# A change to a kernel

A Trainium2 kernel in raw Bass. Each change is traced through the code before it is run; then its result is given, and at the end why.

## The inputs

From the reference program:

~~~python
D_MODEL = 2048
BATCH = 1
SEQ = 256
DEPTH = 1
GRID_W = 64
D_ATTN = D_MODEL // 2
HEAD_DIM = 128
N_ATTN_HEADS = D_ATTN // HEAD_DIM
WIN_R = 8
WIN_C = 16
D_REC = D_MODEL - D_ATTN
REC_BLOCKS = 8
REC_BLOCK_W = D_REC // REC_BLOCKS
CONV_W = 4
C_RG = 8.0
D_IN_PROJ = 3 * D_ATTN + 2 * D_REC
D_FF = -(-8 * D_MODEL // (3 * 256)) * 256
D_PLE = 256
EPS = 1e-6
NEG_INF = -1e9
A_HEADS = D_MODEL // (2 * HEAD_DIM)
A_WIDTH = A_HEADS * HEAD_DIM
DILATED_PAIRS = ((128, 1), (512, 4), (2048, 16))
BLK = 128
ROPE_THETA = 500000.0
A_ROT_DIM = HEAD_DIM // 4
B_HEADS = D_MODEL // (2 * HEAD_DIM)
MLA_Q_RANK = D_MODEL // 4
MLA_KV_RANK = D_MODEL // 4
MLA_NOPE = 128
MLA_ROPE = 64
MLA_V = 128
B_WIDTH = B_HEADS * MLA_V
MIX_WIDTH = A_WIDTH + B_WIDTH
IN_SPLITS = [A_WIDTH, 2 * A_WIDTH, 3 * A_WIDTH, 3 * A_WIDTH + MLA_Q_RANK,
             3 * A_WIDTH + MLA_Q_RANK + MLA_KV_RANK]
IN_COLS = 3 * A_WIDTH + MLA_Q_RANK + MLA_KV_RANK + MLA_ROPE
PEER_HEADS = 8
PEER_N_KEYS = 128
def setup_inputs(seed=0):
    out = dict(first_inputs(seed))
    for name, value in second_inputs(seed + 1).items():
        if name != "x":
            out[name + "_2"] = value
    return out
def setup_inputs(seed=0):
    import zlib
    import numpy as np
    out = dict(_drawn_inputs(seed))
    spreads = {}
    factors = {'b_rg_a': 8.0, 'b_rg_i': 6.383, 'g_ple_pre': 3.607}
    for name, (base, spread) in spreads.items():
        noise = np.random.default_rng([zlib.crc32(name.encode()), seed]).standard_normal(out[name].shape)
        drawn = base * np.exp(spread * noise) if base else spread * noise
        out[name] = __import__('jax').numpy.asarray(drawn.astype(out[name].dtype))
    for name, factor in factors.items():
        out[name] = (out[name] * factor).astype(out[name].dtype)
    return out
~~~

## The kernel

This version passes the check below. Parts that the changes do not touch are left out, as marked.

~~~python
from contextlib import ExitStack, contextmanager
import numpy as np
import concourse.bass as bass
from concourse import mybir
ALU = mybir.AluOpType
ACT = mybir.ActivationFunctionType
AXX = mybir.AxisListType.X
F32 = mybir.dt.float32
F32R = mybir.dt.float32r
I32 = mybir.dt.int32
U32 = mybir.dt.uint32
P = 128
S = 256
T = S // P
D = 2048
KD = D // P
# ... lines 17 to 19 left out
GRID_W, ROWS = 64, S // 64
WIN_R, WIN_C = 8, 16
# ... lines 22 to 24 left out
KF = FF // P
# ... lines 26 to 28 left out
LAT = 512
# ... lines 30 to 33 left out
NEXP = NKEY * NKEY
NEB = NEXP // P
RAW = 4
PARTS = 4
WOVEN = 48
# ... lines 39 to 41 left out
BAND = 512
CH = 2048
SLOTS = 8
DOWN = KF
HID_Q = KF // 4
ADA_W = 512
ADA_G = 6 * D // ADA_W
ADA_EARLY = 1
ADA_DOWN = ADA_EARLY + KF // 4
ADA_FFN = ADA_DOWN + 7
ADA_U = ADA_FFN + 1
ADA_U_FIRST = WOVEN
ADA_U_STEPS = (ADA_G - ADA_U) * KD
DOWN_ADA = (ADA_FFN - ADA_DOWN) * KD
def down_ada(m):
    return range(max(m - 3, 0) * DOWN_ADA // (DOWN - 3), max(m - 2, 0) * DOWN_ADA // (DOWN - 3))
def down_ada_loads(m):
    def at(i):
        return max(0, 3 + -(-(2 * i - 6) * (DOWN - 3) // DOWN_ADA))
    return [i for i in range(2, DOWN_ADA // 2) if at(i) == m]
def down_ada_ends(g):
    return next(m for m in range(DOWN) if (g - ADA_DOWN + 1) * KD <= down_ada(m).stop)
ADA_SLOTS = 8
# ... lines 65 to 72 left out
N_IN = 40
# ... lines 74 to 91 left out
def build_program(nc, io):
    PLAN, N_CHUNKS = stream_plan()
    with ExitStack() as ctx:
        place = {}
        def sb(name, shape, dt=F32):
            place[name] = -(-nc.sbuf_base // 32) * 32
            return ctx.enter_context(nc.sbuf_tensor(name, shape, dt))
        def rounded(name, over, first, words):
            return nc.alloc_sbuf_tensor_at(name, [P, words], F32R, offset=place[over] + 4 * first)
        sems = {}
        def sem(name):
            if name not in sems:
                sems[name] = ctx.enter_context(nc.semaphore(name))
            return sems[name]
        ring = sb("ring", [P, SLOTS * CH])
        resid = sb("resid", [P, T, D])
        nat = sb("nat", [P, T, D])
        xT = sb("xT", [P, KD, S])
        aux = sb("aux", [P, 2, D])
        big = sb("big", [P, KF * S])
# ... lines 112 to 118 stand in the diff
        modc = sb("modc", [P, 2, KD])
        ssq = sb("ssq", [P, T, 4])
        st = sb("st", [P, 32])
        stats = sb("stats", [P, T, 4, 6])
        mv = sb("mv", [P, T, 2])
        sp = sb("sp", [P, 4, 2 * RB])
        mxs = sb("mxs", [P, 2, 2 * T])
        den = sb("den", [P, 2, 2 * T])
# ... lines 127 to 148 left out
        bias1 = misc[:, 0:NH * 6 * GRID_W].rearrange("p (h r c) -> p h r c", h=NH, r=6)
        rg_w = misc[:, 3072:3072 + 32 * P].rearrange("p (z g b c) -> p z g b c", z=2, g=2, b=RB)
        scratch1 = misc[:, 3072:5120]
# ... lines 152 to 157 stand in the diff
        dot_sum = misc[:, 6656:7168].rearrange("p (b s) -> p b s", b=2)
        rotT = misc[:, 4096:4096 + 9 * S].rearrange("p (h s) -> p h s", h=9)
        rope_scr = misc[:, 4096:4096 + 4 * 288]
        scratch2 = misc[:, 4096:4096 + 1536]
        scratch3 = misc[:, 0:1536]
        heads_sq = misc[:, 6656:7168].rearrange("p (b s) -> p b s", b=2)
        subk = misc[:, 6400:6656].rearrange("p (a k) -> p a k", a=2)
        qb = misc[:, 0:2 * S].rearrange("p (b s) -> p b s", b=2)
# ... lines 166 to 186 left out
        ada_acc_u = auxf[:, 0:ADA_W]
        mod_rows_u = auxf[:, ADA_W:ADA_W + D]
        def beside(name, over, lo_over, lo_first):
            gap = (place[lo_over] - place[over]) // 4 + lo_first
            both = rounded(name, over, 0, gap + KD * S)
            hi = both[:, 0:KD * S].rearrange("p (k s) -> p k s", k=KD)
            lo = both[:, gap:gap + KD * S].rearrange("p (k s) -> p k s", k=KD)
            def pair(k):
                at = both[:, k * S:(k + 1) * S]
# ... lines 196 to 234 left out
        weight_dram = nc.dram_tensor("weight_dram", [P, NEB * S], F32).ap()
        ple_dram = nc.dram_tensor("ple_dram", [P, T * D], F32).ap()
        gelu_dram = nc.dram_tensor("gelu_dram", [P, NEB * S], F32).ap()
        mod_dram = nc.dram_tensor("mod_dram", [6, D], F32).ap()
        ada_loaded = [sem(f"ada_loaded{i}") for i in range(ADA_SLOTS // 2)]
        multiplied = sem("multiplied")
        taken = sem("taken")
        for n in ("x_in", "cols_in", "consts_in", "bias_in", "rg_in", "bias_masked", "dve_step", "act_step",
# ... lines 243 to 249 stand in the diff
                  "score_out", "out_ready", "out_done", "sk_in", "mixed_out", "iota_done",
                  "topk_exp_in", "topk_exp_out", "modc_ready", "softplus_in", "softplus_exp",
# ... lines 252 to 268 left out
        def wait_multiplied(eng, phase, j, it=0, per=0):
# ... lines 270 to 276 left out
        def ada_bank(g):
            return bank[0 if isinstance(g, int) and ADA_DOWN - 1 <= g < ADA_DOWN + 3 else 4]
        def wait_bank(pe, phase, o, it=0, per=0):
# ... lines 280 to 282 left out
        def loop(eng, n):
            return eng.Fori(0, n)
        class Steps:
# ... lines 286 to 297 left out
            def loop(self, n, per):
                with self.eng.Fori(0, n) as it:
                    start, self.off = self.n, it * per
                    yield it
                    assert self.n == start + per, (self.n - start, per)
                self.off = 0
                self.n = start + n * per
# ... lines 305 to 412 left out
        class PacedDVE:
# ... lines 414 to 418 left out
            def biased(self, h):
# ... lines 420 to 434 left out
                v.tensor_scalar(mxs[:, h % 2, T:2 * T], mxs[:, h % 2, 0:T], -1.0, None, ALU.mult).then_inc(
# ... lines 436 to 448 left out
            def low(self, h):
                v, kind, steps, g = self.v, self.kind, self.steps, self.off + h
                v.wait_ge(sem(f"{kind}_sq"), g + 1)
                if self.sums:
                    sq, total, done = self.sums
                    if h:
                        i = v.tensor_tensor(total, sq(0) if h == 1 else total, sq(h), ALU.add)
                        if h == NH - 1:
                            i.then_inc(done, 1)
                        else:
                            steps.link(i)
                v.scalar_tensor_tensor(out=self.lo[:, h, :], in0=bank[7][:, 0:S],
                                       scalar=self.gain_of(h), in1=self.hi[:, h, :].bitcast(F32), op0=ALU.mult,
                                       op1=ALU.subtract).then_inc(sem(f"{kind}_lo"), 1)
        class PacedACT:
# ... lines 464 to 483 left out
            def out(self, h):
# ... lines 485 to 487 left out
                a.activation(self.hi[:, h, :], ps, ACT.Copy, scale=self.gain_of(h)).then_inc(sem(f"{kind}_hi"), 1)
# ... lines 489 to 492 left out
        def split_turn_hi(a, name, n, hi, scale):
            for k in range(n):
                a.wait_ge(sem("x_turned"), TURN_AT[name] + k + 1)
                a.activation(hi[:, k, :], bank[4 + k % 4][:, 0:S], ACT.Copy, scale=scale(k)).then_inc(
# ... lines 497 to 508 left out
        def mod_lo(v, steps, name, k, hi, lo):
# ... lines 510 to 515 left out
            v.tensor_tensor(lo[:, k, :], pT[:, k % 2, :], hi[:, k, :].bitcast(F32), ALU.subtract).then_inc(
                sem("x_lo_out"), 1)
        def split_turn_lo(v, name, n, hi, lo, scale):
            for k in range(n):
                v.wait_ge(sem("x_hi_out"), TURN_AT[name] + k + 1)
                v.scalar_tensor_tensor(out=lo[:, k, :], in0=bank[4 + k % 4][:, 0:S], scalar=scale(k),
                                       in1=hi[:, k, :].bitcast(F32), op0=ALU.mult, op1=ALU.subtract).then_inc(
# ... lines 523 to 525 left out
        def _(sp_):
# ... lines 527 to 530 left out
            def ada_load(j, g, ada_to=ada_ring):
                s = 2 * j % ADA_SLOTS
                sp_.wait_ge(sem("ada_used"), KD * g + 2 * j + 2)
# ... lines 534 to 548 left out
            sp_.wait_ge(sem("ada_used"), ADA_SLOTS)
# ... lines 550 to 617 left out
            sp_.wait_ge(sem("mod_ready"), ADA_G)
# ... lines 619 to 628 left out
        def _(pe):
            pe.wait_ge(sem("pT_in"), 16)
            def pproj_panel(c):
# ... lines 632 to 634 left out
                for t in range(T):
                    for k in range(2):
                        at = (c % 2) * 2 * BAND + k * BAND
# ... lines 638 to 647 left out
            pe.wait_ge(sem("ones_set"), 1)
# ... lines 649 to 705 left out
            def wout_chunk(n, halves=range(T), between=None):
# ... lines 707 to 712 left out
                hi, lo = ((heads1_hi, heads1_lo), (rec1_hi, rec1_lo))[part]
                return moving_chunk(n, lambda t: wout_bank(2 * (i // 2) + t), of_half(hi, 4 * q),
                                    of_half(lo, 4 * q), q == 0, q == 1, halves, between)
            def mean(part):
                pe.wait_ge(sem("heads_summed"), part + 1)
                for t in range(T):
# ... lines 719 to 728 stand in the diff
            pe.wait_ge(sem("at1_lo"), NH)
            for n in range(N_IN + 1, N_IN + 13):
                if n == N_IN + 8:
                    pe.wait_ge(sem("rec_lo_out"), RB)
                wout_chunk(n).then_inc(multiplied, 1)
                if n in (N_IN + 2, N_IN + 5):
                    mean((n - N_IN) // 5)
            for n in range(N_IN + 13, N_IN + 16):
# ... lines 737 to 778 left out
            pe.wait_ge(sem("mod_ready"), ADA_DOWN - 1)
            def down_chunk(m, halves=range(T), between=None):
                half, q, c = m // (2 * HID_Q), m // 2 % HID_Q, 2 * (m // (2 * HID_Q)) + m % 2
                high_first = m == DOWN - 1 and 0 in halves
                if 0 in halves:
                    pe.wait_ge(sem("hi_ready" if high_first else "lo_ready"), SPLIT_DOWN + m + 1)
                    pe.wait_ge(sem("hid_ready"), half * HID_Q + q + 1)
                    if q == 0 and half:
                        pe.wait_ge(sem("mod_ready"), ADA_DOWN + 3)
# ... lines 788 to 802 left out
            def down_sums(m):
                if m == 2:
# ... lines 805 to 811 stand in the diff
            for m in range(DOWN - 3):
                down_chunk(m, between=lambda: down_sums(m)).then_inc(multiplied, 1)
            for m in range(DOWN - 3, DOWN):
                i = down_chunk(m, (0,))
                if m >= DOWN - 2:
                    i.then_inc(sem("down_half"), 1)
            for m in range(DOWN - 3, DOWN):
# ... lines 819 to 822 left out
            pe.wait_ge(sem("mod_ready"), ADA_FFN)
# ... lines 824 to 845 left out
                                    each=(lambda k: n4_next(4 * q + k)) if c == 0 else None)
            for k in range(4):
# ... lines 848 to 856 stand in the diff
            pe.wait_ge(sem("hn_ready"), 3)
            pe.wait_ge(sem("mod_ready"), ADA_U)
# ... lines 859 to 1108 left out
            with loop(pe, WOVEN // PARTS - 1) as it:
                for j in range(PARTS):
                    dots_of_block(j + PARTS, it)
            dots_of_block(ADA_U_FIRST, 0)
            for g in range(ADA_U, ADA_G):
                first = ADA_U_FIRST + 1 + (g - ADA_U) * KD
                with loop(pe, KD // PARTS) as it:
# ... lines 1116 to 1122 stand in the diff
            pe.wait_ge(sem("mod_ready"), ADA_G)
            def values_of_block(j, it, start=False, stop=False):
                pe.wait_ge(sem("lo_ready"), SPLIT_EXP + NEB + j + 1 + PARTS * it)
                if j % 2 == 0:
                    pe.wait_ge(sem("coef_ready"), j // 2 + 1 + PARTS // 2 * it)
                for t in reversed(range(T)):
                    if start and t == 0:
                        pe.wait_ge(sem("gelu_done"), NEB)
# ... lines 1131 to 1142 left out
            for t in range(T):
                for j in range(NEB - PARTS, NEB):
                    if t == 0:
                        pe.wait_ge(sem("lo_ready"), SPLIT_EXP + NEB + j + 1)
# ... lines 1147 to 1157 left out
        def _(a):
# ... lines 1159 to 1163 left out
            a.wait_ge(sem("ones_set"), 1)
# ... lines 1165 to 1170 left out
            def copy_out(phase, o, dst, it=0, per_chunks=0, chunk=0, func=ACT.Copy, width=BAND, signal=True):
# ... lines 1172 to 1175 left out
                return i
            def upper_in(n):
                a.wait_ge(raw_loaded[n % RAW], 16 * (n // RAW + 1))
# ... lines 1179 to 1184 stand in the diff
                    .then_inc(sem("ple_copied"), 1)
            a.wait_ge(sem("x_in"), 16 * T)
            a.activation(resid[:, 1, :], nat[:, 1, :], ACT.Square, accum_out=st[:, 1:2]).then_inc(sem("x_normed"), 1)
# ... lines 1188 to 1191 left out
            a.activation(nat[:, 1, :], nat[:, 1, :], ACT.Copy, scale=st[:, 17:18]).then_inc(sem("x_normed"), 1)
# ... lines 1193 to 1195 left out
            for k in range(KD):
                a.wait_ge(sem("x_turned"), TURN_AT["n1"] + k + 1)
                a.activation(x1_hi[:, k, :], bank[4 + k % 4][:, 0:S], ACT.Copy, scale=x_gain(k)).then_inc(
# ... lines 1199 to 1285 left out
            a.wait_ge(multiplied, N_IN)
# ... lines 1287 to 1295 left out
            def heads_out(c):
                for t in range(T):
                    wait_multiplied(a, "wout", 2 * c + 1)
                    a.activation(mixed1[:, t, c * BAND:(c + 1) * BAND], wout_bank(2 * c + t)[:, :], ACT.Copy,
                                 scale=st[:, 20 + t:21 + t]).then_inc(taken, 1)
            for i in range(4, 13):
                if i == 4:
                    heads_out(0)
                if i in (4, 6, 8):
                    heads_out(i // 2 - 1)
# ... lines 1306 to 1311 stand in the diff
                             accum_out=ssq[:, t, c:c + 1]).then_inc(sem("mixed_sq"), 1)
                a.wait_ge(sem("mixed_sq"), n + 1)
# ... lines 1314 to 1325 left out
            for t in range(T):
# ... lines 1327 to 1332 left out
                a.activation(nat[:, t, 1024:2048], resid[:, t, 1024:2048], ACT.Copy, scale=st[:, 16 + t:17 + t]).then_inc(
# ... lines 1334 to 1337 left out
            def ffn_upper(j, it=0):
                a.wait_ge(raw_loaded[j % RAW], 16 * ((SPLIT_GU + j) // RAW + 1) + 32 * it)
                wait_multiplied(a, "gateup", j - PARTS, it, 8)
                a.activation(ffn_hi[j % PARTS], ffn_raw[j % RAW], ACT.Copy).then_inc(sem("hi_ready"), 1)
            def gated(it, uppers):
                for j in range(4):
# ... lines 1344 to 1347 left out
                    for c in (2 * j, 2 * j + 1):
                        if c < uppers:
# ... lines 1350 to 1355 stand in the diff
                a.activation(ffn_hi[m % PARTS], ffn_raw[m % RAW], ACT.Copy).then_inc(sem("hi_ready"), 1)
            def hidden_hi(n):
# ... lines 1358 to 1360 left out
                a.activation(hid_part(n)[:, 0], hid_raw[n % HID_Q], ACT.Copy).then_inc(sem("hid_hi"), 1)
# ... lines 1362 to 1366 left out
            def down_out(o):
                wait_multiplied(a, "down", 2 * HID_Q * (o // 4) + 2 * HID_Q - 2 + o // 2 % 2)
                a.activation(nat[:, o % 2, o // 2 * BAND:(o // 2 + 1) * BAND], down_bank(o)[:, :], ACT.Copy)
# ... lines 1370 to 1372 left out
            for m in range(4, DOWN):
                if m % 2 == 0 and 2 <= m // 2 < 2 * HID_Q:
                    hidden_hi(m // 2)
# ... lines 1376 to 1381 stand in the diff
                a.activation(ffn_hi[j % PARTS], ffn_raw[j % RAW], ACT.Copy).then_inc(sem("hi_ready"), 1)
            def down_squares(t):
                for c in (2, 3):
                    if t == 0:
                        a.wait_ge(sem("down_half"), c - 1)
                    else:
                        wait_multiplied(a, "down", DOWN - 4 + c)
# ... lines 1389 to 1398 left out
            def n4_upper(k):
                a.wait_ge(sem("x_turned"), TURN_AT["n4"] + k + 1)
                a.activation(n4_hi[:, k, :], bank[4 + k % 4][:, 0:S], ACT.Copy, scale=n4_gain(k)).then_inc(
# ... lines 1402 to 1427 left out
            for j in range(4, 16):
                if j % 4 == 3:
                    if j == 7:
                        a.wait_ge(sem("root_taken"), 4)
                    for t in range(T):
# ... lines 1433 to 1438 stand in the diff
                             bias=st[:, 26 + t:27 + t]).then_inc(sem("hn_ready"), 1)
            def x_uppers(q):
# ... lines 1441 to 1445 left out
            a.activation(idle[:, 0:1], ones[:, 0:1], ACT.Sigmoid)
# ... lines 1447 to 1470 left out
            def lat_upper(k):
                a.wait_ge(sem("x_turned"), TURN_AT["n6"] + k + 1)
                a.activation(lat_hi[:, k, :], bank[4 + k % 4][:, 0:S], ACT.Copy, scale=lat_gain(k)).then_inc(
                    sem("x_hi_out"), 1)
            def heads_turned(chunk):
                turned, _, ta = turn_sems("tq")
                for e in range(*TURN_CHUNK[chunk]):
                    if e % 2:
                        a.wait_ge(turned, e + 1)
                        a.activation(natT[:, e - 1, :], bank[4 + e % 4][:, 0:S], ACT.Copy).then_inc(ta, 1)
# ... lines 1481 to 1484 left out
            def pair_out(i, o, half):
                for s in range(2):
                    at = (4 * (i % 2) + 2 * s) * S
                    wait_multiplied(a, "mla", i - UQR_AT)
                    a.activation(aux[:, half, at:at + 2 * S], out_bank("mla", o + s)[:, :], ACT.Copy).then_inc(taken, 1)
# ... lines 1490 to 1496 left out
            for i in range(4, P2_N - 3):
                at, s_ = (at2, i - 30) if i < 41 else (at3, i - 42)
# ... lines 1499 to 1570 left out
            def query(j, it):
# ... lines 1572 to 1574 left out
                a.activation(qb[:, j % 2, :], out_bank("pq", j)[:, 0:S], ACT.Copy).then_inc(taken, 1)
            def score_copy(j, it):
                a.wait_ge(sem("scores"), it * 8 + j + 1)
                a.activation(score[:, it * 8 + j, :], bank[4 + j % 2][:, 0:S], ACT.Copy).then_inc(sem("score_out"), 1)
# ... lines 1579 to 1587 left out
            def upper(j, it=0, first=False):
                a.wait_ge(raw_loaded[j % RAW], 16 * (SPLIT_EXP // RAW + j // RAW + 1) + 16 * it)
                if not first:
                    a.wait_ge(sem("expert_used"), j - PARTS + 1 + PARTS * it)
                a.activation(part_hi[j % PARTS], raw[j % RAW], ACT.Copy).then_inc(
                    sem("hi_ready"), 1)
            def gelu(j, it=0, first=False):
                a.wait_ge(sem("dots_summed"), j + 1 + PARTS * it)
                if j % 2 == 0 and not first:
                    a.wait_ge(gelu_stored[j // 2 % 2], 16 * (j // 4) + 16 * it)
                a.activation(gelu_out[:, j // 2 % 2, (j % 2) * S:(j % 2 + 1) * S],
                             dot_sum[:, j % 2, :], ACT.Gelu).then_inc(sem("gelu_done"), 1)
                if j % 2:
                    a.wait_ge(sem("gelu_done"), j + 1 + PARTS * it)
                    if isinstance(it, int):
                        a.dma_start(gelu_dram[:, (j - 1) * S:(j + 1) * S], gelu_out[:, j // 2 % 2, :]).then_inc(
                            gelu_stored[j // 2 % 2], 16)
                    else:
                        a.dma_start(gelu_dram[:, bass.ds(((j - 1) + PARTS * it) * S, 2 * S)],
                                    gelu_out[:, j // 2 % 2, :]).then_inc(gelu_stored[j // 2 % 2], 16)
            for j in range(WOVEN):
                upper(PARTS + j)
# ... lines 1610 to 1620 stand in the diff
                    a.wait_ge(sem("expert_used"), NEB + 2 * q - 2 + PARTS * it)
                a.activation(coef_hi[:, q % 2, :], weight_in[:, q % 2, :], ACT.Copy).then_inc(sem("coef_hi_ready"), 1)
            for j in range(PARTS):
                upper(NEB + j)
                gelu(NEB - PARTS + j)
# ... lines 1626 to 1642 left out
        def _(v):
# ... lines 1644 to 1646 left out
            def roots(count, eps, n=2, src=0, dst=16, parts=None):
                rms_n[0] += 1
                v.tensor_scalar(st[:, src:src + n], st[:, src:src + n], 1.0 / count, eps, ALU.mult, ALU.add)\
                    .then_inc(sem("rms_in"), 1)
# ... lines 1651 to 1657 stand in the diff
            lam = cols[:, COLS["lam"]:COLS["lam"] + 2 * RB]
            link(v.tensor_scalar(sp[:, 0, :], lam, -1.0, None, ALU.mult))
            v.tensor_tensor(sp[:, 0, :], sp[:, 0, :], lam, ALU.max).then_inc(sem("softplus_in"), 1)
# ... lines 1661 to 1673 left out
            v.memset(mxs[:, 0, 0:1], 0.0).then_inc(sem("root_taken"), 1)
# ... lines 1675 to 1682 left out
            def lower_in(n, part=None):
                v.wait_ge(sem("hi_ready"), n + 1)
                cs = slice(0, CH) if part is None else slice(part * CH // 2, (part + 1) * CH // 2)
                i = v.tensor_tensor(raw_lo[n % RAW][:, cs], ffn_raw[n % RAW][:, cs], ffn_hi[n % PARTS][:, cs].bitcast(F32),
                                    ALU.subtract)
                if part == 0:
                    mark(i)
                else:
                    i.then_inc(sem("lo_ready"), 1)
# ... lines 1692 to 1694 left out
            for k in range(KD):
                v.wait_ge(sem("x_hi_out"), TURN_AT["n1"] + k + 1)
                v.scalar_tensor_tensor(out=x1_lo[:, k, :], in0=bank[4 + k % 4][:, 0:S], scalar=x_gain(k),
                                       in1=x1_hi[:, k, :].bitcast(F32), op0=ALU.mult, op1=ALU.subtract).then_inc(
# ... lines 1699 to 1741 left out
            def bias_1(h, t):
                at = 2 - 2 * t
# ... lines 1744 to 1785 left out
            v.memset(mxs[:, 0, 0:1], 0.0).then_inc(sem("ada_used"), ADA_SLOTS)
            v.wait_ge(sem("ada_used"), ADA_SLOTS)
            v.memset(mxs[:, 0, 0:1], 0.0).then_inc(sem("ada_rowsum"), 1)
# ... lines 1789 to 1806 left out
            for b in range(RB):
# ... lines 1808 to 1810 left out
                v.scalar_tensor_tensor(out=rec1_lo[:, b, :], in0=recH[:, b * S:(b + 1) * S], scalar=gain("g_rec_out")(b),
                                       in1=rec1_hi[:, b, :].bitcast(F32), op0=ALU.mult, op1=ALU.subtract).then_inc(
                    sem("rec_lo_out"), 1)
            lower_in(N_IN + 6)
            v.tensor_reduce(conv_tmp[:, 1, :], rec1_sq.rearrange("p k s -> p s k"), AXX, ALU.add).then_inc(
                sem("heads_summed"), 1)
            lower_in(N_IN + 7)
            v.wait_ge(sem("cact_ready"), 1)
            def ada(k, g, ring_=ada_ring, acc=ada_acc):
# ... lines 1820 to 1835 stand in the diff
                v.tensor_tensor(mod_row[0:1, :], ada_bank(g)[0:1, 0:ADA_W], mod_row[0:1, :], ALU.add).then_inc(
                    sem("mod_ready"), 1)
            def some_ada(first):
                for k in range(first, first + 4):
                    ada(k % KD, k // KD)
            def mixed_in(n, t, c):
# ... lines 1842 to 1851 left out
                v.memset(mxs[:, 0, 0:1], 0.0).then_inc(sem("mixed_piece"), 1)
# ... lines 1853 to 1861 left out
            lower_in(N_IN + 8)
            mean_roots(1)
            v.memset(conv_tmp[:, :, :], 0.0).then_inc(sem("zeros_set"), 1)
            lower_in(N_IN + 9)
            some_ada(4)
            lower_in(N_IN + 10)
# ... lines 1868 to 1875 stand in the diff
            lower_in(N_IN + 13)
            lower_in(N_IN + 14)
            mixed_in(2, 0, 1)
            mixed_in(3, 1, 1)
            lower_in(N_IN + 15)
            for t in range(T):
# ... lines 1882 to 1896 left out
                v.memset(mxs[:, 0, 0:1], 0.0).then_inc(sem("root_taken"), 1)
# ... lines 1898 to 1933 left out
            def down_lower(m):
                v.wait_ge(sem("hi_ready"), SPLIT_DOWN + m + 1)
                v.tensor_tensor(raw_lo[m % RAW], ffn_raw[m % RAW], ffn_hi[m % PARTS].bitcast(F32), ALU.subtract)\
                    .then_inc(sem("lo_ready"), 1)
            def hidden_lo(n):
                v.wait_ge(sem("hid_hi"), n + 1)
                v.tensor_tensor(hid_part(n)[:, 1], hid_raw[n % HID_Q], hid_part(n)[:, 0].bitcast(F32),
                                ALU.subtract).then_inc(sem("hid_ready"), 1)
# ... lines 1942 to 1947 left out
            for m in range(3, DOWN):
                if m % 2 == 0 and 2 <= m // 2 < 2 * HID_Q:
                    hidden_lo(m // 2)
                if 2 * HID_Q + 6 <= m < 2 * HID_Q + 10:
# ... lines 1952 to 1954 left out
                    v.wait_ge(sem("row_in"), 16 * (T + 3))
                    mark(v.tensor_tensor(nat[:, o % 2, cs], nat[:, o % 2, cs], aux[:, 1, cs], ALU.mult))
# ... lines 1957 to 1971 stand in the diff
                v.tensor_tensor(raw_lo[j % RAW], ffn_raw[j % RAW], ffn_hi[j % PARTS].bitcast(F32), ALU.subtract)\
                    .then_inc(sem("lo_ready"), 1)
# ... lines 1974 to 1980 left out
            def down_taken(t, c):
                cs = slice(c * BAND, (c + 1) * BAND)
                v.wait_ge(sem("down_sq"), 2 * t + c - 1)
                v.tensor_tensor(nat[:, t, cs], down_bank(2 * c + t)[:, :], aux[:, 1, cs], ALU.mult).then_inc(taken, 1)
# ... lines 1985 to 1995 left out
            def n4_lower(k):
                v.wait_ge(sem("x_hi_out"), TURN_AT["n4"] + k + 1)
                v.scalar_tensor_tensor(out=n4_lo[:, k, :], in0=bank[4 + k % 4][:, 0:S], scalar=n4_gain(k),
                                       in1=n4_hi[:, k, :].bitcast(F32), op0=ALU.mult, op1=ALU.subtract).then_inc(
# ... lines 2000 to 2020 left out
            v.memset(mxs[:, 0, 0:1], 0.0).then_inc(sem("root_taken"), 1)
# ... lines 2022 to 2031 left out
            for j in range(4, 16):
# ... lines 2033 to 2039 left out
                    v.wait_ge(sem("modc_in"), 32)
                    v.tensor_scalar(modc[:, 0, :], modc[:, 0, :], 1.0, None, ALU.add).then_inc(sem("modc_ready"), 1)
# ... lines 2042 to 2048 stand in the diff
            def gated_sum(t):
                gated_piece(3, t)
# ... lines 2051 to 2059 left out
            def normed(t):
                link(v.tensor_scalar(st[:, 26 + t:27 + t], mv[:, t, 0:1], st[:, 16 + t:17 + t], -1.0, ALU.mult, ALU.mult))
                v.memset(mxs[:, 0, 0:1], 0.0).then_inc(sem("root_taken"), 1)
# ... lines 2063 to 2072 left out
            v.tensor_scalar(nat[:, 1, 0:D // 2], resid[:, 1, 0:D // 2], mv[:, 1, 0:1], st[:, 17:18],
                            ALU.subtract, ALU.mult).then_inc(sem("hn_ready"), 1)
# ... lines 2075 to 2095 left out
            def lat_norm(c):
# ... lines 2097 to 2103 left out
                for t in range(T):
                    at = lat[:, t, c * LAT:(c + 1) * LAT]
# ... lines 2106 to 2112 left out
            def lat_lower(k):
                v.wait_ge(sem("x_hi_out"), TURN_AT["n6"] + k + 1)
                v.scalar_tensor_tensor(out=lat_lo[:, k, :], in0=bank[4 + k % 4][:, 0:S], scalar=lat_gain(k),
                                       in1=lat_hi[:, k, :].bitcast(F32), op0=ALU.mult, op1=ALU.subtract).then_inc(
# ... lines 2117 to 2180 left out
            for i in range(3, P2_N - 3):
                at, s_ = (at2, i - 30) if i < 41 else (at3, i - 42)
# ... lines 2183 to 2187 left out
                if i == 11:
                    v.wait_ge(taken, out_no("qk2", 0))
                    v.wait_ge(sem("mod_out"), 16 * ADA_U)
# ... lines 2191 to 2197 left out
                if i in (11, 18, 22, 26):
                    v.memset(mxs[:, 0, 0:1], 0.0).then_inc(sem("rope_done"), 1)
                if i in TURN_CHUNK:
                    heads_turned(i)
                if i in (35, 36):
# ... lines 2203 to 2205 left out
                    if i == 36:
                        v.memset(mxs[:, 0, 0:1], 0.0).then_inc(sem("rotq_ready"), 1)
# ... lines 2208 to 2245 left out
            def scales2(t, then):
                one_root(t, 1.0, EPS_LN, mv[:, t, 1:2], then)
                link(v.tensor_scalar(st[:, 26 + t:27 + t], mv[:, t, 0:1], st[:, 16 + t:17 + t], -1.0, ALU.mult, ALU.mult))
                v.memset(mxs[:, 0, 0:1], 0.0).then_inc(sem("root_taken"), 1)
# ... lines 2250 to 2262 left out
            v.memset(mxs[:, 0, 0:1], 0.0).then_inc(sem("root_taken"), 1)
# ... lines 2264 to 2267 left out
            v.tensor_scalar(nat[:, 1, 0:D // 2], resid[:, 1, 0:D // 2], mv[:, 1, 0:1], st[:, 17:18],
                            ALU.subtract, ALU.mult).then_inc(sem("h2_ready"), 1)
            lower_in(SPLIT_PQ)
            v.wait_ge(sem("root_taken"), 8)
            v.memset(mxs[:, 0, 0:1], 0.0).then_inc(sem("score_out"), 2)
# ... lines 2273 to 2291 left out
            def lower(j, it=0):
                v.wait_ge(sem("hi_ready"), SPLIT_EXP + j + 1 + PARTS * it)
                v.tensor_tensor(part_lo[j % PARTS], raw[j % RAW],
                                part_hi[j % PARTS].bitcast(F32), ALU.subtract).then_inc(sem("lo_ready"), 1)
# ... lines 2296 to 2307 left out
            def shifted():
                val4 = tk_val.rearrange("p t h k -> p (t h) k")
                v.tensor_tensor(tk_abf[:, 0].rearrange("p t h k -> p (t h) k"), val4,
                                val4[:, :, 0:1].to_broadcast([P, T * 2, 16]), ALU.subtract).then_inc(
# ... lines 2312 to 2316 left out
            def hot(t, a_):
                at = tk_ab[:, a_, t * 32:(t + 1) * 32]
# ... lines 2319 to 2338 left out
            def all_chosen():
                v.memset(mxs[:, 0, 0:1], 0.0).then_inc(sem("chosen"), 1)
# ... lines 2341 to 2426 left out
            def coefficients_lo(q, it=0):
                v.wait_ge(sem("coef_hi_ready"), q + 1 + PARTS // 2 * it)
                v.tensor_tensor(coef_lo[:, q % 2, :], weight_in[:, q % 2, :], coef_hi[:, q % 2, :].bitcast(F32),
                                ALU.subtract).then_inc(sem("coef_ready"), 1)
# ... lines 2431 to 2441 stand in the diff
                    g = ADA_U + i // KD - 1
                    at = (g - ADA_U) * ADA_W
                    v.wait_ge(sem("ada_rowsum"), g + 2)
                    v.tensor_tensor(mod_rows_u[0:1, at:at + ADA_W], ada_bank(g)[0:1, 0:ADA_W],
# ... lines 2446 to 2453 stand in the diff
                    coefficients(q + 1, it)
                    coefficients_lo(q + 1, it)
                    lower(NEB + PARTS + 2 * q, it)
                    lower(NEB + PARTS + 2 * q + 1, it)
            coefficients(NEB // 2 - 1)
            coefficients_lo(NEB // 2 - 1)
# ... lines 2460 to 2474 left out
        def _(g_):
# ... lines 2476 to 2493 left out
            for half in range(2):
                q = slice(GRID_W * half, GRID_W * (half + 1))
                rest = GRID_W - WIN_C
                lo = bias1[q, :, :, WIN_C:GRID_W].rearrange("p h r c -> p (h r) c")
                hi = bias1[q, :, :, 0:rest].rearrange("p h r c -> p (h r) c")
# ... lines 2499 to 2507 left out
            g_.wait_ge(multiplied, N_IN)
            for t in range(T):
                g_.dma_start(resid[:, t, :], io["x"][0, t * P:(t + 1) * P, :]).then_inc(sem("row_in"), 16)
            g_.wait_ge(multiplied, N_IN + 8)
            row_in(aux[:, 0, :], "g_mix_post", sem("row_in"))
            def mod_piece(g):
                at = bass.ds(g * ADA_W, ADA_W) if not isinstance(g, int) else slice(g * ADA_W, (g + 1) * ADA_W)
                flat = mod_dram.rearrange("(o m) d -> o (m d)", o=1)
                if not isinstance(g, int):
                    g_.wait_ge(sem("mod_out"), 16 * g)
                    g_.nop(nofuse=True)
                g_.dma_start(mod_row[0:1, :], io["b_ada"][:, at]).then_inc(sem("mod_b_in"), 16)
                g_.wait_ge(sem("mod_ready"), g + 1)
                g_.nop(nofuse=True)
                g_.dma_start(flat[:, at], mod_row[0:1, :]).then_inc(sem("mod_out"), 16)
# ... lines 2523 to 2525 left out
            row_in(aux[:, 1, :], "g_ffn_post", sem("row_in"))
            row_in(aux[:, 0, :], "g_ple_post", sem("row_in"))
# ... lines 2528 to 2531 left out
            g_.wait_ge(sem("mod_out"), 16 * ADA_FFN)
# ... lines 2533 to 2537 left out
            g_.wait_ge(sem("mod_out"), 16 * ADA_U)
# ... lines 2539 to 2586 left out
            g_.wait_ge(sem("mod_ready"), ADA_G)
            def load_pair(q, it=0):
                at = slice(2 * q * S, (2 * q + 2) * S) if isinstance(it, int) else \
                    bass.ds((2 * q + PARTS * it) * S, 2 * S)
                g_.dma_start(weight_in[:, q % 2, :], weight_dram[:, at]).then_inc(pair_loaded[q % 2], 16)
                g_.dma_start(gelu_in[:, q % 2, :], gelu_dram[:, at]).then_inc(pair_loaded[q % 2], 16)
# ... lines 2593 to 2595 left out
            for b in range(2):
                g_.wait_ge(gelu_stored[b], 16 * NEB // 4)
            g_.wait_ge(sem("expert_used"), NEB)
            g_.wait_ge(sem("mod_u_out"), 16)
            done = 0
            for n, (name, m) in enumerate(((None, G2), ("ln2_g", 0), ("ln2_b", 0), (None, None))):
                rounds = NEB // PARTS // 4 if n < 3 else NEB // PARTS - 1 - done
                with loop(g_, rounds) as it:
                    for q in range(2):
                        g_.wait_ge(sem("coef_ready"), q + 1 + PARTS // 2 * done + PARTS // 2 * it)
# ... lines 2606 to 2683 left out
~~~

## The check

Each version is built for the chip and then run in the instruction-level simulator with its race detector on. The run must end, and the outputs must be finite and agree with the reference within bounds. A version can fail by a data race, a semaphore race, a deadlock, NaN or inf, wrong values, a read of memory that it has not written, or a refusal by the build. The simulator fills memory that was never written with NaN and refuses most reads of bytes that still belong to an earlier tile.

## Change 1, to the kernel above

~~~diff
--- before.py
+++ after.py
@@ -112,7 +112,9 @@
         misc = sb("misc", [P, 7168])
         cols = sb("cols", [P, NCOLS])
         ident = sb("ident", [P, P])
-        ones = sb("ones", [P, P])
+        sb("ones", [P, P])
+        ones_r = rounded("ones_r", "ones", 0, P)[:, :]
+        ones = ones_r.bitcast(F32)
         rope_t = sb("rope_t", [P, T, 2 * (ROT_A + ROT_B)])
         pT = sb("pT", [P, 2, S])
         conv_tmp = sb("conv_tmp", [P, 2, S])
@@ -152,6 +154,8 @@
         ada_ring = misc[:, 0:ADA_SLOTS * ADA_W].rearrange("p (s c) -> p s c", s=ADA_SLOTS)
         ada_acc = misc[:, 4096:4096 + ADA_W]
         mod_row = misc[:, 5120:5120 + ADA_W]
+        ada_hi, ada_lo = (rounded(n, "misc", at, ADA_W)[:, :] for n, at in (("ada_hi", 4608), ("ada_lo", 5632)))
+        ada_hi_u, ada_lo_u = (rounded(n, "aux", at, ADA_W)[:, :] for n, at in (("ada_hi_u", 2560), ("ada_lo_u", 3072)))
         ada_ring_u = misc[:, 2048:2048 + ADA_SLOTS * ADA_W].rearrange("p (s c) -> p s c", s=ADA_SLOTS)
         silu_g = misc[:, 6144:6656].rearrange("p (b s) -> p b s", b=2)
         up_sum = misc[:, 6656:7168].rearrange("p (b s) -> p b s", b=2)
@@ -243,7 +247,7 @@
                   "pool_step", "ones_set", "rms_in", "root_out", "hn_ready", "xr_padded",
                   "conv_done", "gates", "gates_taken", "gates_ready", "rec_b2", "rec_root",
                   "rec_scan", "rec_sum", "rec_sq", "row_in", "ssq_in", "resid_piece", "silu_done",
-                  "ada_used", "ada_sum", "ada_rowsum", "mod_ready", "mod_b_in", "mod_out",
+                  "ada_used", "ada_rounded", "ada_sum", "ada_rowsum", "mod_ready", "mod_b_in", "mod_out",
                   "cact_ready", "modc_in", "misc_in", "lat_ready", "rope_done", "rotq_ready",
                   "rows_in", "h2_ready", "scores", "staged", "zeros_set", "hi_ready", "lo_ready",
                   "expert_used", "gelu_done", "coef_raw", "coef_hi_ready", "coef_ready",
@@ -719,10 +723,10 @@
                     m = pe.matmul(bank[5][:, 2 * part + t:2 * part + t + 1], conv_tmp[:, part, t * P:(t + 1) * P],
                                   ones[:, 0:1], start=True, stop=True)
                 m.then_inc(sem("means"), 1)
-            def ada_sum(g, acc=ada_acc):
+            def ada_sum(g, hi=ada_hi, lo=ada_lo):
                 pe.wait_ge(sem("ada_sum"), g + 1)
-                m = pe.matmul(ada_bank(g)[0:1, 0:ADA_W], ones[:, 0:1], acc, start=True, stop=True)
-                m.then_inc(sem("ada_rowsum"), 1)
+                pe.matmul(ada_bank(g)[:, 0:ADA_W], ones_r, hi, start=True, stop=False)
+                pe.matmul(ada_bank(g)[:, 0:ADA_W], ones_r, lo, start=False, stop=True).then_inc(sem("ada_rowsum"), 1)
             pe.wait_ge(sem("at1_lo"), 4)
             pe.wait_ge(taken, out_no("wout", 0))
             wout_chunk(N_IN, between=lambda: at1.values(NH - 1)).then_inc(multiplied, 1)
@@ -805,7 +809,7 @@
                     pe.wait_ge(taken, out_no("down", 0))
                     ada_sum(ADA_DOWN - 1)
                 for g in range(ADA_DOWN, ADA_FFN - 1):
-                    if m == down_ada_ends(g) - 1:
+                    if m == down_ada_ends(g):
                         if g >= ADA_DOWN + 3:
                             pe.wait_ge(taken, out_no("down", 4))
                         ada_sum(g)
@@ -848,9 +852,10 @@
                 n4_turn(k)
             for j in range(13):
                 pgate_chunk(j).then_inc(multiplied, 1)
-            ada_sum(ADA_FFN)
             for j in range(13, 16):
                 m = pgate_chunk(j, (0,))
+                if j == 13:
+                    ada_sum(ADA_FFN)
             m.then_inc(sem("pgate_half"), 1)
             for j in range(13, 16):
                 pgate_chunk(j, (1,)).then_inc(multiplied, 1)
@@ -1116,7 +1121,7 @@
                     for j in range(PARTS):
                         dots_of_block(first + j, it)
                 dots_of_block(first + KD, 0) if g == ADA_G - 1 else None
-                ada_sum(g, ada_acc_u)
+                ada_sum(g, ada_hi_u, ada_lo_u)
             for j in range(ADA_U_FIRST + ADA_U_STEPS + 2, NEB):
                 dots_of_block(j, 0)
             pe.wait_ge(sem("score_out"), 2 + 16)
@@ -1179,6 +1184,10 @@
                 if n >= PARTS:
                     a.wait_ge(multiplied, n - PARTS + 1)
                 a.activation(ffn_hi[n % PARTS], ffn_raw[n % RAW], ACT.Copy).then_inc(sem("hi_ready"), 1)
+            def ada_upper(g, acc=ada_acc, hi=ada_hi):
+                a.wait_ge(sem("ada_used"), ADA_SLOTS + KD * g + KD)
+                a.wait_ge(sem("ada_rowsum"), g + 1)
+                a.activation(hi, acc, ACT.Copy).then_inc(sem("ada_rounded"), 1)
             def ple_out(o):
                 a.wait_ge(sem("pproj_done"), o // 2 + 1)
                 a.activation(pproj_out[:, o % 2, o // 2 * BAND:(o // 2 + 1) * BAND], bank[o % 4][:, :], ACT.Copy)\
@@ -1306,6 +1315,8 @@
                 if i == 6:
                     root(6, 10)
                 upper_in(N_IN + 3 + i)
+                if i == 11:
+                    ada_upper(0)
             def mixed_squares(n, t, c):
                 a.wait_ge(sem("mixed_piece"), n + 1)
                 a.activation(bank[5][:, :], mixed1[:, t, c * BAND:(c + 1) * BAND], ACT.Square,
@@ -1350,6 +1361,7 @@
                             ffn_upper(PARTS + c, it)
                         else:
                             down_upper(c - uppers)
+                ada_upper(ADA_EARLY + it)
             def down_upper(m):
                 a.wait_ge(raw_loaded[m % RAW], 16 * ((SPLIT_DOWN + m) // RAW + 1))
                 wait_multiplied(a, "down", m - PARTS)
@@ -1376,6 +1388,9 @@
                 if 2 * HID_Q + 2 <= m < 2 * HID_Q + 6:
                     down_out(m - 2 * HID_Q - 2)
                 down_upper(m)
+                for g in range(ADA_DOWN, ADA_FFN):
+                    if m == down_ada_ends(g):
+                        ada_upper(g)
             def pgate_upper(j):
                 a.wait_ge(raw_loaded[j % RAW], 16 * ((SPLIT_PG + j) // RAW + 1))
                 wait_multiplied(a, "pgate", j - PARTS)
@@ -1433,6 +1448,8 @@
                         gate_out(j // 4 - 1, t)
                 if j > 4:
                     pgate_upper(j)
+                if j == 13:
+                    ada_upper(ADA_FFN)
             def n5_half(t, first, last):
                 a.wait_ge(sem("root_taken"), 5 + t)
                 a.activation(nat[:, t, first:last], resid[:, t, first:last], ACT.Identity, scale=st[:, 16 + t:17 + t],
@@ -1610,11 +1627,16 @@
                 gelu(j, first=j < PARTS)
                 if j in EXP_AT:
                     choice_exp(EXP_AT[j])
-            done = WOVEN // PARTS - 1
-            with loop(a, NEB // PARTS - 2 - done) as it:
+            for g in range(ADA_U, ADA_G):
+                with loop(a, KD // PARTS) as it:
+                    for j in range(PARTS):
+                        upper(WOVEN + (g - ADA_U) * KD + PARTS + j, it)
+                        gelu(WOVEN + (g - ADA_U) * KD + j, it)
+                ada_upper(g, ada_acc_u, ada_hi_u)
+            with loop(a, (NEB - WOVEN - ADA_U_STEPS) // PARTS - 1) as it:
                 for j in range(PARTS):
-                    upper((2 + done) * PARTS + j, it)
-                    gelu((1 + done) * PARTS + j, it)
+                    upper(WOVEN + ADA_U_STEPS + PARTS + j, it)
+                    gelu(WOVEN + ADA_U_STEPS + j, it)
             def coefficients_hi(q, it=0, first=False):
                 a.wait_ge(sem("coef_raw"), q + 1 + PARTS // 2 * it)
                 if not first:
@@ -1651,7 +1673,7 @@
                 v.wait_ge(sem("root_out"), rms_n[0])
                 got = st[:, 2:4] if n == 2 else st[:, 8:12]
                 link(v.reciprocal(st[:, dst:dst + n], got))
-            v.memset(ones[:, :], 1.0).then_inc(sem("ones_set"), 1)
+            v.memset(ones, 1.0).then_inc(sem("ones_set"), 1)
             mark(v.memset(xrT[:, :, 0:2], 0.0))
             v.memset(xrT[:, :, 2 + S:XP], 0.0).then_inc(sem("xr_padded"), 1)
             v.wait_ge(sem("cols_in"), 16)
@@ -1820,16 +1842,18 @@
                 s = k % ADA_SLOTS
                 v.wait_ge(ada_loaded[s // 2], 16 * (KD // ADA_SLOTS) * g + 16 * (k // ADA_SLOTS + 1))
                 if k == 0:
-                    v.wait_ge(sem("ada_rowsum"), g + 1)
+                    if not isinstance(g, int) or g:
+                        v.wait_ge(sem("ada_sum"), g)
                     i = v.tensor_scalar(acc, ring_[:, s, :], cact[:, k:k + 1], None, ALU.mult)
                 else:
                     v.wait_ge(sem("ada_used"), ADA_SLOTS + KD * g + k)
                     i = v.scalar_tensor_tensor(out=acc, in0=ring_[:, s, :], scalar=cact[:, k:k + 1],
                                                in1=acc, op0=ALU.mult, op1=ALU.add)
                 i.then_inc(sem("ada_used"), 1)
-            def ada_end(g):
-                v.wait_ge(sem("ada_used"), ADA_SLOTS + KD * g + KD)
-                v.memset(mxs[:, 0, 1:2], 0.0).then_inc(sem("ada_sum"), 1)
+            def ada_end(g, acc=ada_acc, hi=ada_hi, lo=ada_lo):
+                v.wait_ge(sem("ada_rounded"), g + 1)
+                v.wait_ge(sem("ada_rowsum"), g + 1)
+                v.tensor_tensor(lo, acc, hi.bitcast(F32), ALU.subtract).then_inc(sem("ada_sum"), 1)
             def ada_row(g):
                 v.wait_ge(sem("ada_rowsum"), g + 2)
                 v.wait_ge(sem("mod_b_in"), 16 * g + 16)
@@ -1868,8 +1892,8 @@
             some_ada(8)
             lower_in(N_IN + 11)
             some_ada(12)
+            lower_in(N_IN + 12)
             ada_end(0)
-            lower_in(N_IN + 12)
             v.wait_ge(sem("row_in"), 16 * (T + 1))
             mixed_in(0, 0, 0)
             mixed_in(1, 1, 0)
@@ -1957,15 +1981,20 @@
                 if m == 3:
                     ada_row(ADA_DOWN - 1)
                 for g in range(ADA_DOWN, ADA_FFN):
-                    if m == down_ada_ends(g) + 2:
+                    if m == down_ada_ends(g) + 3:
                         ada_row(g)
+                ended = [g for g in range(ADA_DOWN, ADA_FFN) if m == down_ada_ends(g)]
                 for i in down_ada(m):
-                    ada(i % KD, ADA_DOWN + i // KD)
-                    if i % KD == KD - 1:
-                        ada_end(ADA_DOWN + i // KD)
+                    if not ended or ADA_DOWN + i // KD == ended[0]:
+                        ada(i % KD, ADA_DOWN + i // KD)
                 down_lower(m)
+                for g in ended:
+                    ada_end(g)
+                    for i in down_ada(m):
+                        if ADA_DOWN + i // KD > g:
+                            ada(i % KD, ADA_DOWN + i // KD)
             for g in range(ADA_DOWN, ADA_FFN - 1):
-                if down_ada_ends(g) + 2 >= DOWN:
+                if down_ada_ends(g) + 3 >= DOWN:
                     ada_row(g)
             def pgate_lower(j):
                 v.wait_ge(sem("hi_ready"), SPLIT_PG + j + 1)
@@ -2042,7 +2071,7 @@
                 if 5 <= j < 13:
                     ada(2 * (j - 5), ADA_FFN)
                     ada(2 * (j - 5) + 1, ADA_FFN)
-                if j == 12:
+                if j == 13:
                     ada_end(ADA_FFN)
             ada_row(ADA_FFN)
             lower_in(SPLIT_P2)
@@ -2431,11 +2460,13 @@
             for j in range(WOVEN, NEB):
                 if j == NEB - 2:
                     coefficients_lo(0)
+                i = j - ADA_U_FIRST
                 lower(j + PARTS - 1)
+                if i in range(KD, ADA_U_STEPS + 1, KD):
+                    ada_end(ADA_U + i // KD - 1, ada_acc_u, ada_hi_u, ada_lo_u)
                 dots_summed(j)
                 if j == NEB - 3:
                     coefficients(0)
-                i = j - ADA_U_FIRST
                 if i == 0:
                     v.wait_ge(sem("mod_u_in"), 16)
                 if i in (KD + 2, 2 * KD + 2, 3 * KD + 2, 4 * KD + 2):
@@ -2446,8 +2477,6 @@
                                     mod_rows_u[0:1, at:at + ADA_W], ALU.add).then_inc(sem("mod_ready"), 1)
                 if 0 <= i < ADA_U_STEPS:
                     ada(i % KD, ADA_U + i // KD, ada_ring_u, ada_acc_u)
-                    if i % KD == KD - 1:
-                        ada_end(ADA_U + i // KD)
             lower(NEB + PARTS - 1)
             with loop(v, NEB // PARTS - 1) as it:
                 for q in range(2):
~~~

### Trace

1. Hunks in order.
   - `ones` becomes an F32R tensor `ones_r` laid over the old slot, with `ones` as its F32 bitcast.
   - New F32R tiles: `ada_hi` misc 4608:5120, `ada_lo` misc 5632:6144, `ada_hi_u` aux 2560:3072, `ada_lo_u` aux 3072:3584.
   - New semaphore `ada_rounded`.
   - PE `ada_sum` becomes two F32R matmuls into `ada_bank(g)[:, 0:512]`, all 128 partitions.
   - The down-phase sum moves from chunk ends-1 to ends, and the ADA_FFN sum moves inside chunk 13.
   - ACT gains `ada_upper`, called in wout (i == 11), in `gated`, in down, in pgate (j == 13) and in the expert phase, where its loop is split.
   - The memset goes through the F32 view.
   - DVE `ada` k == 0 waits `ada_sum >= g`, and `ada_end` writes lo. Its calls move, and `ada_row` goes to ends+3.

2. Constants. KF = 44, DOWN = 44, ADA_G = 24, ADA_DOWN = 12, ADA_FFN = 19, ADA_U = 20, DOWN_ADA = 112, ADA_U_STEPS = 64. `down_ada_ends` is the smallest m with (m-2)*112//41 >= 16(g-11): g=12..18 gives 8, 14, 20, 26, 32, 38, 43.

3. Operands. The stationary is [128,128] F32R, the moving [128,512] F32R, the output [128,512] fp32, which is exactly one 2 KiB bank. The first matmul has `start=True` and the second `start=False`, so hi clears the bits and lo adds, as the Trainium skill's PSUM page describes. All columns of the stationary are 1.0, so row 0 holds the column sum that `ada_row` reads. 1.0 needs no rounding. Does the build demand that an F32R operand be written by an F32R instruction? `hi` and `lo` are. `ones_r` is written by an F32 memset over a tensor declared F32R. The Trainium skill does not say, and a refusal cannot be derived from the printed lines. This stays a residual risk.

4. The handshake for one g. DVE's 16 steps bring `ada_used` to 8+16g+16. ACT waits for that and for `ada_rowsum >= g+1` (the initial 1 plus g sums), so `hi` is no longer read by PE's sum g-1. ACT then raises `ada_rounded` to g+1. DVE waits on that and on the same rowsum, writes `lo`, and raises `ada_sum` to g+1. PE waits on `ada_sum` g+1, which covers both DVE's write and, through it, ACT's.

5. Can `ada(0, g+1)` overwrite `acc` too early? Readers of `acc` are now ACT and DVE, no longer PE. `v.wait_ge(sem("ada_sum"), g)` there has value g+1, reached when the lo subtract completes, itself after `ada_rounded`. Both readers are finished. For g = 0 there is no previous reader of this kind; the removed wait for rowsum 1 was on DVE's own memset.

6. The first writes of the new misc pieces. `rg_w` spans 3072:7168, so hi and lo overlap it. Its consumers feed the recurrence, whose output DVE splits into `rec1_lo` before the ada steps. ACT's write waits for `ada_used` 24, so it inherits that. `mod_row` ends at 5632 and `silu_g` begins at 6144, so lo touches neither. `ada_acc` ends at 4608, where hi begins. `scratch2` and `rotT` overlap, but their names and phase are later. Some other aliases are in left-out lines.

7. wout. ACT at i = 11 does `upper_in(N_IN+14)`, which waits `multiplied >= N_IN+11`, needing lower N_IN+10. DVE reaches `ada_end(0)` after lower N_IN+12, whose hi came at ACT i = 9. ACT's `root(6, 10)` at i = 6 is served by `mean_roots(1)` before lower N_IN+9. No cycle.

8. Gate/up. ACT calls `ada_upper(1+it)` at the end of body `it`. Rowsum it+2 needs PE's sum of g = it. The printed `ada_sum(ADA_DOWN - 1)` at down m == 2 shows that PE sums group 11 one body late, so it does not hold up the chunks of the same body. The DVE and PE bodies themselves are left out; the place of `ada_end` there cannot be read. The last body gives group 11: `ada_upper(11)`, then PE's sum at chunk 2, then `ada_row(11)` at DVE m = 3 before lower 3, which PE chunk 2 does not need.

9. Down, g = 12. DVE m = 8: steps up to 16, lower 8, `ada_end(12)`. ACT m = 8: `down_upper(8)` waits for chunk 4, then `ada_upper(12)` waits for the steps that DVE issues before lower 8. PE in chunk 8 waits for `ada_sum` 13. `ada_row(12)` at m = 11 needs of PE only chunk 8. Middle, g = 14: `down_ada(20)` runs to 49, one step past 48. That step belongs to group 15, so the `ended` filter postpones it until after `ada_end(14)`; it runs exactly once.

10. Does PE's `mod_ready >= 15` at chunk 22 deadlock with `ada_row(14)`, now at DVE m = 23? DVE must pass m = 22: hi 22 requires multiplied chunk 18. At m = 23 `ada_row(14)` precedes lower 23 and requires PE's sum in chunk 20, already behind. PE at chunk 22 is thus released.

11. g = 15: chunk 26 waits `taken` for the first-half outputs, made by ACT at m = 24..27. ACT's m = 26 `ada_upper(15)` needs rowsum 16, from chunk 20, and DVE's steps at m = 26. ACT then reaches m = 27, needing chunk 23. This progresses. The bank is reread before overwriting: row g-1 comes at 11, 17, 23, 29, 35, 41, each before the next end (14, 20, ..., 43). For g = 18, ACT and DVE finish it at m = 43; `multiplied` 39 suffices for that upper.

12. SP ring loads wait on a step count. Deferring a few steps behind lower(ends) needs raw chunk ends, whose load goes before the later ada load by `at(i)` being one chunk later. Closed.

13. pgate. Steps finish at j = 12; ACT sums up at j = 13 after upper 13 (needs chunk 9); DVE `ada_end(19)` at j = 13. PE performs chunk 13 half 0 and then `ada_sum(19)`; chunk 12 was already accumulating the same column group before the old sum, so bank 4 acquires no new owner from this move. `mod_ready` ADA_U guards what follows.

14. Widening to 128 partitions: are partitions 1..127 of banks 4 and 0 owned by another? The old write filled all 512 columns of partition 0, and other printed users of bank 4 take all partitions, so they would already have met partition 0.

15. Expert ACT loops. Old: uppers 52..127, gelus 48..123. New: four groups of 16 give uppers 52..115, gelus 48..111; three trips of 4 add uppers 116..127, gelus 112..123. Bases are multiples of 4, so slot parity and `gelu_stored` values match.

16. g = 20: ACT, after gelu(63), waits `ada_used` 344, given by DVE at j = 63. DVE at j = 64 does lower 67 (upper 67 needs expert_used 64), then `ada_end(20)`, then dots_summed(64). PE has done block 64 and waits for that sum. Last, g = 23: DVE i = 64, j = 112; PE has done 113, whose lower is earlier; the row read at i = 66 needs rowsum 25. `range(KD, 65, KD)` includes 64.

17. aux: `mod_rows_u` ends at 512+2048 = 2560, where `ada_hi_u` starts; lo ends at 3584 of 4096. No printed alias collides; others are left out.

18. Weighing. The riskiest new access is ACT's read of `acc` and write of `hi`, beside DVE's next group; `v.wait_ge(sem("ada_rounded"), g + 1)` and the `ada_sum` wait in `ada` close it, with `ada_rowsum >= g+1` closing hi. No fault follows from the printed lines. What remains is a build rule on the F32 memset of `ones_r` and the unseen gate/up body. The forecast is a pass.

Verdict before the run: it passes the check (chance of passing: 77 in 100).

### Result

The version passed the check. It also gave the right result on a Trainium2 chip.

## Why change 1 passed

A near version read memory that it had not written, or went out of bounds:

~~~text
RuntimeError: Attempt to read data for sbuf tensor ones_r_49 (id: 29) accessed memory that's potentially conflicting with
  - ones (line 98, 
~~~

From that version to this one:

~~~diff
--- before.py
+++ after.py
@@ -113,5 +113,7 @@
         cols = sb("cols", [P, NCOLS])
         ident = sb("ident", [P, P])
-        ones = sb("ones", [P, P])
+        sb("ones", [P, P])
+        ones_r = rounded("ones_r", "ones", 0, P)[:, :]
+        ones = ones_r.bitcast(F32)
         rope_t = sb("rope_t", [P, T, 2 * (ROT_A + ROT_B)])
         pT = sb("pT", [P, 2, S])
@@ -153,5 +155,4 @@
         ada_acc = misc[:, 4096:4096 + ADA_W]
         mod_row = misc[:, 5120:5120 + ADA_W]
-        ones_r = rounded("ones_r", "ones", 0, P)[:, :]
         ada_hi, ada_lo = (rounded(n, "misc", at, ADA_W)[:, :] for n, at in (("ada_hi", 4608), ("ada_lo", 5632)))
         ada_hi_u, ada_lo_u = (rounded(n, "aux", at, ADA_W)[:, :] for n, at in (("ada_hi_u", 2560), ("ada_lo_u", 3072)))
@@ -1673,5 +1674,5 @@
                 got = st[:, 2:4] if n == 2 else st[:, 8:12]
                 link(v.reciprocal(st[:, dst:dst + n], got))
-            v.memset(ones[:, :], 1.0).then_inc(sem("ones_set"), 1)
+            v.memset(ones, 1.0).then_inc(sem("ones_set"), 1)
             mark(v.memset(xrT[:, :, 0:2], 0.0))
             v.memset(xrT[:, :, 2 + S:XP], 0.0).then_inc(sem("xr_padded"), 1)
@@ -1983,14 +1984,14 @@
                     if m == down_ada_ends(g) + 3:
                         ada_row(g)
+                ended = [g for g in range(ADA_DOWN, ADA_FFN) if m == down_ada_ends(g)]
                 for i in down_ada(m):
-                    if i % KD == 0 and i:
-                        down_lower(m)
-                        ada_end(ADA_DOWN + i // KD - 1)
-                    ada(i % KD, ADA_DOWN + i // KD)
-                ends = down_ada(m).stop
-                if not any(i % KD == 0 and i for i in down_ada(m)):
-                    down_lower(m)
-                if ends % KD == 0 and ends in range(down_ada(m).start + 1, ends + 1):
-                    ada_end(ADA_DOWN + ends // KD - 1)
+                    if not ended or ADA_DOWN + i // KD == ended[0]:
+                        ada(i % KD, ADA_DOWN + i // KD)
+                down_lower(m)
+                for g in ended:
+                    ada_end(g)
+                    for i in down_ada(m):
+                        if ADA_DOWN + i // KD > g:
+                            ada(i % KD, ADA_DOWN + i // KD)
             for g in range(ADA_DOWN, ADA_FFN - 1):
                 if down_ada_ends(g) + 3 >= DOWN:
~~~

The easiest break is the new stationary read: both matmuls in `ada_sum` take `ones_r`, so those bytes must have been written under that tensor's name. In this version `ones = ones_r.bitcast(F32)` makes `ones` a view of `ones_r`, so `v.memset(ones, 1.0)` writes the tensor that PE reads, after `pe.wait_ge(sem("ones_set"), 1)`.

In the near version `ones = sb("ones", [P, P])` was a separate tensor with `ones_r` laid over it, and the memset wrote `ones[:, :]`. The message names exactly this pair: a read of `ones_r_49` "potentially conflicting with" `ones`. The deciding rule, that the simulator refuses most reads of bytes last written under an overlapping tensor's name, comes from the message and the check's rule on bytes belonging to an earlier tile. The bytes would have been 1.0 either way; the near version on a chip is not run.

The handshake holds too. ACT's `a.wait_ge(sem("ada_rowsum"), g + 1)` protects `hi` and DVE's same wait protects `lo`. `v.wait_ge(sem("ada_rounded"), g + 1)` orders `lo` after `hi`, and `v.wait_ge(sem("ada_sum"), g)` keeps the next group off `acc` until both readers finish. The near version also ordered the down-phase steps differently; its message says nothing about that.

The trace in hindsight. The forecast was right. Steps 4 and 5 decided it, closing the handshake on `acc`, `hi` and `lo`. Step 3 came to the right line but asked only about "an F32 memset over a tensor declared F32R"; it never asked under which tensor name the bytes were written, which is what the near version broke. The pass settles that doubt: the memset through the F32 view was accepted. The recounts hold: ends 8, 14, 20, 26, 32, 38, 43; `ada_used` 344; uppers 52 to 127; rowsum 25. Steps 8, 12 and 13 rested partly on left-out lines, and step 13's "bank 4 acquires no new owner" was a guess; the pass supports them.

To carry over. When a rounded tensor is laid over existing SBUF bytes to give a matmul an F32R operand, check that the writer reaches those bytes through that same tensor or, for a memset like the one here, a bitcast of it, since the simulator refuses a read of bytes still owned by the other name.
